# A change to a kernel

A Trainium2 kernel in raw Bass. Each change is traced through the code before it is run; then its result is given, and at the end why.

## The inputs

From the reference program:

~~~python
D_MODEL = 1024
BATCH = 1
SEQ = 256
DEPTH = 2
CHUNK = 64
Q_BLOCK = 128
N_A_LAYERS = DEPTH // 2
N_B_LAYERS = DEPTH - N_A_LAYERS
SSM_GROUP = 16
SSM_GROUPS = D_MODEL // SSM_GROUP
SSM_STATE = 64
DT_MIN = 0.001
DT_MAX = 0.1
N_HEADS = 16
QK_NOPE_DIM = 64
QK_ROPE_DIM = 32
V_HEAD_DIM = 64
Q_LORA_RANK = 256
KV_LORA_RANK = 256
ROPE_THETA = 10000.0
ATTN_SCALE = 1.0 / math.sqrt(QK_NOPE_DIM + QK_ROPE_DIM)
D_FF = ((8 * D_MODEL + 3 * 256 - 1) // (3 * 256)) * 256
EPS = 1e-6
HEAD_DIM = 64
MEM_LEN = 256
MEM_HEADS = 4
MEM_W = MEM_HEADS * HEAD_DIM
MIX_W = D_MODEL
BR_W = MIX_W - MEM_W
A_HEADS = BR_W // HEAD_DIM
B_HEADS = BR_W // (2 * HEAD_DIM)
LORA_W = 64
LORA_A = 64
N_A = DEPTH // 2
N_B = DEPTH - N_A
A_SHIFT = 3 * BR_W + LORA_W + LORA_A
A_IN = A_SHIFT + BR_W + 2 * MEM_W
B_IN = 2 * BR_W + 2 * MEM_W
NORM_EPS = 1e-6
LNX_EPS = 64e-5
_drawn_inputs = setup_inputs
def setup_inputs(seed=0):
    out = dict(first_inputs(seed))
    for name, value in second_inputs(seed + 1).items():
        if name != "x":
            out[name + "_2"] = value
    return out
def setup_inputs(seed=0):
    import zlib
    import numpy as np
    out = dict(_drawn_inputs(seed))
    spreads = {}
    factors = {'norm1_g': 7.839,
     'norm2_g': 2.709,
     's5_lam_re': 200.0,
     's5_b_glu': 8.0,
     'kv_ada_b': 3.423,
     'kv_norm_g': 8.0,
     'kv_a_norm_g': 8.0,
     'k_nope_norm_g': 8.0,
     'k_rope_norm_g': 8.0,
     'mla_q_norm_g': 8.0,
     'mla_q_nope_norm_g': 8.0,
     'mla_q_rope_norm_g': 8.0,
     'mem_norm_2': 8.0,
     'a_lnx_b_2': 22.008,
     'b_lam_k1_2': 25.53,
     'post_norm_2': 2.799,
     'a_w2_2': 8.0,
     'a_a0_2': 8.0,
     'a_a2_2': 3.308,
     'a_k_k_2': 8.0,
     'a_k_a_2': 8.0,
     'a_r_k_2': 2.908,
     'a_lnx_w_2': 8.0,
     'kv_norm_2': 8.0,
     'b_lam_q2_2': 2.921,
     'b_lam_k2_2': 32.109,
     'b_subln_2': 22.161}
    for name, (base, spread) in spreads.items():
        noise = np.random.default_rng([zlib.crc32(name.encode()), seed]).standard_normal(out[name].shape)
        drawn = base * np.exp(spread * noise) if base else spread * noise
        out[name] = __import__('jax').numpy.asarray(drawn.astype(out[name].dtype))
    for name, factor in factors.items():
        out[name] = (out[name] * factor).astype(out[name].dtype)
    return out
~~~

## The kernel

This version passes the check below. Parts that the changes do not touch are left out, as marked.

~~~python
from contextlib import ExitStack
import math
import numpy as np
import concourse.bass as bass
from concourse import mybir
F32 = mybir.dt.float32
I32 = mybir.dt.int32
ALU = mybir.AluOpType
ACT = mybir.ActivationFunctionType
AX_X = mybir.AxisListType.X
P = 128
T = 256
D = 1024
# ... lines 14 to 23 left out
H1, DN, DR, DV = 16, 64, 32, 64
DQK = DN + DR
# ... lines 26 to 36 left out
HB = 6
# ... lines 38 to 42 left out
SLOTS = 6
# ... lines 44 to 63 left out
def shape_constants():
# ... lines 65 to 95 left out
    for l in range(6):
        b = 1 << l
        hi, lo = t[None, :], row[:, None]
# ... lines 99 to 102 left out
    bias = np.zeros((P, HB, 2, T), np.float32)
# ... lines 104 to 136 left out
def blocks_kernel(nc, a, constants, out):
    ctx = ExitStack()
    with ctx:
# ... lines 140 to 156 left out
        psum = ctx.enter_context(nc.psum_tensor("psum", [P, 8, 512], F32))
        sems = {}
        def done(name):
            if name not in sems:
                sems[name] = ctx.enter_context(nc.semaphore(name))
            return sems[name]
# ... lines 163 to 169 left out
        use = {}
# ... lines 171 to 174 left out
            def step(self):
                self.n += 1
                self.last = (done(self.name), self.n)
                return done(self.name), 1
            def signals(self, name):
                made[name] = made.get(name, 0) + 1
                self.last = (done(name), made[name])
                return done(name), 1
            def empties(self, key):
                b, n = use[key]
                self.last = (emptied[b], n)
                return emptied[b], 1
        def next_bank(key, pool="a"):
            b = POOLS[pool][turns[pool] % len(POOLS[pool])]
            turns[pool] += 1
            n = bank_uses[b]
            bank_uses[b] += 1
            use[key] = (b, n + 1)
            return emptied[b], n
        def fills(key):
            return filled[use[key][0]], 1
        def filled_at(key):
            b, n = use[key]
            return filled[b], n
        def emptied_at(key):
            b, n = use[key]
            return emptied[b], n
        def bank_of(key):
            return psum[:, use[key][0], :]
# ... lines 204 to 208 left out
        ident, ones, half = con("ident"), con("ones"), con("half")
# ... lines 210 to 319 left out
        v1 = m1(2 * D).rearrange("p (b n) -> p b n", n=D)
        HEADS_AT = m1.o
        qh = m1(H1 * T).rearrange("p (h t) -> p h t", t=T)
        kh = m1(H1 * T).rearrange("p (h t) -> p h t", t=T)
        k_sq = kh[:, :, :].rearrange("p h t -> p (h t)")[:, 0:2 * H1 * DN].rearrange("p (b h n) -> p b h n", b=2, n=DN)
        q_sq = qh[:, :, :].rearrange("p h t -> p (h t)")[:, 0:2 * H1 * DQK].rearrange("p (b h n) -> p b h n", b=2, n=DQK)
        o1 = m1(KC * T).rearrange("p (k t) -> p k t", t=T)
# ... lines 327 to 333 left out
        pslots = m1(SLOTS * T).rearrange("p (i t) -> p i t", t=T)
        tslots = m1(4 * T).rearrange("p (i t) -> p i t", t=T)
        soft = m1(3 * 32).rearrange("p (m u) -> p m u", u=32)
# ... lines 337 to 395 left out
        both = f2(SLOTS * 2 * T).rearrange("p (s c t) -> p s c t", c=2, t=T)
# ... lines 397 to 403 left out
        def head(u):
            h = u // 2
            return slice(h % 2 * HD, h % 2 * HD + HD), h // 2, slice(u % 2 * P, u % 2 * P + P)
        def memory(l):
# ... lines 408 to 415 left out
                return mixT[l][r, NBR + c, t]
            return Attention(
                f"memory{l}", 2 * MW // HD, query, key, lambda u: T,
                lambda u, kb: v_mem[l][:, kb, u // 2 * HD:u // 2 * HD + HD], dst, lambda u: (u // 2 % 2 * HD, HD),
                (pslots2, tslots2, soft2))
        UPDATES = [None, ("dn", 0), ("wo1",), ("dn", 1)]
        class Attention:
            def __init__(self, name, n, query, key, keys, value, dst, width, buffers):
# ... lines 424 to 437 stand in the diff
            rows_ = w.rearrange("(k p) n -> p k n", p=P)
            for i in order or range((n_cols + 255) // 256):
                m = min(256, n_cols - 256 * i)
                weights.append((rows_[:, :, 256 * i:256 * i + m], (rows_.shape[1], m), (*name, i)))
        def swiglu_weights(l):
            wg, wu = [a[x][l].rearrange("(k p) n -> p k n", p=P) for x in ("ffn_w_gate", "ffn_w_up")]
            wd = a["ffn_w_down"][l].rearrange("(j k p) n -> j p k n", k=2, p=P)
            for j in range(NDN + 1):
# ... lines 446 to 463 left out
        for i in range(2):
            weights.append((a["mla_w_uq"][0].rearrange("(k p) n -> p k n", p=P)[:, :, i * 8 * DQK:(i + 1) * 8 * DQK],
                            (2, 8 * DQK), ("q1", i, 1, 1)))
# ... lines 467 to 479 left out
        place, turn, before = [], [], []
        for i, (_, _, key) in enumerate(weights):
# ... lines 482 to 498 left out
        def _(eng):
            pe = Program("tensor")
            def mm(dst, w, x, first=True, last=True):
                return eng.matmul(dst, w, x, start=first, stop=last)
# ... lines 503 to 506 left out
            def vector_columns(i, pool):
                eng.wait_ge(done(f"vectors{i}_landed"), 16 * VEC_LOADS[i])
                eng.wait_ge(*next_bank(("vec", i), pool))
                eng.transpose(bank_of(("vec", i))[:, 0:VEC_N[i]], rows[0:VEC_N[i], i * P:(i + 1) * P],
                              ident[0:VEC_N[i], 0:VEC_N[i]]).then_inc(*fills(("vec", i)))
# ... lines 512 to 601 left out
            def kernel_columns(i):
# ... lines 603 to 606 left out
                eng.matmul(ps, ident[0:P5, :], skip[:, i * 512:(i + 1) * 512], start=True, stop=False,
                           skip_group_check=True)
                for x in range(4):
                    last = eng.matmul(ps[:, x * P:(x + 1) * P], kern[:, 4 * i + x, :], ident, start=False, stop=True,
                                      skip_group_check=True)
# ... lines 612 to 665 left out
            def own_inputs(kh, r):
                eng.wait_ge(*next_bank(("y5", kh, r), "b"))
                for x in range(4):
                    for k4 in range(4):
                        g = 32 * kh + 8 * k4 + 2 * x + r
                        eng.matmul(y5_at(kh, r, k4, x), U[:, g, :], toep4[:, :, g, :], start=x == 0, stop=False,
                                   skip_group_check=True)
# ... lines 673 to 680 left out
            def state_outputs(b):
                eng.wait_ge(done("states_ready"), 1)
                eng.wait_ge(done("ca_ready"), 2 * (b + 1) + (BJ - 2 if b else 0))
                kh = b // 2
# ... lines 685 to 730 left out
            for i in range(2, 4):
                eng.wait_ge(*emptied_at(("gt", i)))
# ... lines 733 to 814 left out
            def attend(at, steps=None):
                def scores(u):
                    key = ("s", at.name, u)
                    eng.wait_ge(*next_bank(key))
                    ps = bank_of(key)
                    mm(ps[:, 0:at.keys(u)], at.query(u), at.key(u)).then_inc(*fills(key))
                def transposes(u):
                    key = ("pt", at.name, u)
                    eng.wait_ge(done("prob_" + at.name), u + 1)
                    eng.wait_ge(*next_bank(key, "b"))
                    ps = bank_of(key).rearrange("p (b q) -> p b q", q=P)
                    for kb in range(at.keys(u) // P):
                        last = eng.transpose(ps[:, kb, :], at.pslots[:, u % SLOTS, kb * P:(kb + 1) * P], ident)
                    last.then_inc(*fills(key))
                def values(u):
                    key = ("o", at.name, u)
                    eng.wait_ge(*emptied_at(("pt", at.name, u)))
                    eng.wait_ge(*next_bank(key, "b"))
                    ps = bank_of(key)
                    r, m = at.width(u)
                    nb = at.keys(u) // P
                    for kb in range(nb):
                        last = mm(ps[r:r + m, 0:P], at.value(u, kb), at.tslots[:, u % 4, kb * P:(kb + 1) * P],
                                  kb == 0, kb == nb - 1)
                    last.then_inc(*fills(key))
                for u in steps or range(at.n + LAG + 1):
                    if u < at.n:
                        scores(u)
                    if LAG <= u < at.n + LAG:
                        transposes(u - LAG)
                    if u > LAG:
                        values(u - LAG - 1)
# ... lines 847 to 906 left out
            for i, (name, src) in enumerate((("ckvT", "kva"), ("cqT", "cqt"))):
# ... lines 908 to 911 left out
                for b in range(2):
                    eng.wait_ge(*emptied_at((src, b)))
                    for k in range(2):
                        last = eng.transpose(ps[:, k, b, :], latent_tok[i][:, b, k * P:(k + 1) * P], ident)
                last.then_inc(*fills(name))
            eng.wait_ge(*emptied_at("ckvT"))
            for name, x, width, pool in (("kv", latent[0], 4 * P, "a"), ("q1", latent[1], 4 * DQK, "b")):
# ... lines 919 to 944 left out
            for name, x, pool in (("kT1", k_tok1, "s"), ("qT1", q_tok1, "b")):
                for b in range(2):
                    eng.wait_ge(done(name + "_ready"), b + 1)
                    for g in range(H1 // 4):
# ... lines 949 to 951 left out
                        for h in range(4):
                            last = eng.transpose(ps[0:DQK, h, :], x[:, b, 4 * g + h, :], ident)
                        last.then_inc(*fills(key))
                        if name == "kT1":
                            v_mem_part(4 * b + g)
            keep_warm(3)
            for name in ("kT1", "qT1"):
# ... lines 959 to 966 stand in the diff
            keep_warm(7)
            project("a_in", hT3, A_IN, ready=("h_scaled", 4 * KC), order=A_ORDER[0:4])
            eng.wait_ge(done("w2_landed"), 32)
            eng.wait_ge(done("tanh_ready"), 1)
            for i in range(NBR // 2):
                if i == NBR // 2 - 1:
                    project("a_in", hT3, A_IN, order=A_ORDER[4:5])
# ... lines 974 to 1134 left out
            for i in range(4):
# ... lines 1136 to 1139 left out
                for j in range(2):
                    for k in range(KC) if i > 1 else range(NBR):
                        if i == 0 and j == 0:
                            eng.wait_ge(done("mixed"), KC - NBR + k + 1)
                        last = eng.matmul(ps[:, j, :], out0[i][0][:, k, j * P:(j + 1) * P], mixT[0][:, k, :],
                                          start=(i > 1 and j == 0 and k == 0), stop=(k == (KC if i > 1 else NBR) - 1),
                                          skip_group_check=True)
# ... lines 1147 to 1237 left out
        def _(sp):
# ... lines 1239 to 1246 left out
            def load_vectors(tiles):
                for name, (tile, r, n) in VEC_AT.items():
                    if tile in tiles:
                        src, width = vector_source(name)
                        sp.dma_start(rows[r:r + n, tile * P:tile * P + width], src)\
                          .then_inc(done(f"vectors{tile}_landed"), 16)
            for dst, src in ((lam_rows[:, 0, :], a["s5_lam_re"][0].rearrange("(j r) n -> j (r n)", r=2)),
                             (lam_rows[:, 1, :], a["s5_lam_im"][0].rearrange("(j r) n -> j (r n)", r=2)),
                             (lam_rows[:, 2, 0:2], a["s5_log_dt"][0].rearrange("(j r) -> j r", r=2))):
                sp.dma_start(dst, src).then_inc(done("poles_landed"), 16)
            for m, x in enumerate(("s5_b_re", "s5_b_im")):
                sp.dma_start(raw[m * J5:(m + 1) * J5, :], a[x][0].rearrange("(j r) n q -> j (r n q)", r=2))\
                  .then_inc(done("b_landed"), 16)
            sp.wait_ge(done("rows_clear"), 1)
            load_vectors((0,))
            for m, x in enumerate(("s5_c_re", "s5_c_im")):
                dst = raw[(2 + m) * J5:(3 + m) * J5, :].rearrange("j (q r n) -> j q r n", r=2, n=N5)
                for r in range(2):
                    sp.dma_start(dst[:, :, r, :], a[x][0].rearrange("(j r) q n -> j r q n", r=2)[:, r])\
                      .then_inc(done("c_landed"), 16)
            groups = [a["norm1_g"][0], a["ada_b"][0, 0:D], a["ada_b"][0, D:2 * D], a["s5_d"][0]]
            for m, x in enumerate(groups):
                sp.dma_start(group_rows[:, m, :], x.rearrange("(g q) -> g q", q=P5)).then_inc(done("groups_landed"), 16)
            x4 = a["x"][0].rearrange("(c s) (k n) -> k c s n", s=L5, k=4)
            for k in range(4):
                sp.dma_start(xC_in[32 * k:32 * k + 32, :, :], x4[k]).then_inc(done("xc_landed"), 16)
            sp.dma_start(xN, a["x"][0].rearrange("(b p) d -> p b d", p=P)).then_inc(done("x_landed"), 16)
            load_vectors((1, 2))
            def load(i):
                if before[i] is not None:
                    key = weights[before[i]][2]
                    if key[0] == "down":
                        sp.wait_ge(done("down_used"), (NDN - 1) * key[1] + key[2] + 1)
                    else:
# ... lines 1281 to 1287 stand in the diff
            for t in range(L5 - 1):
                n = P5 * (t + 1)
                sp.dma_start(toep[P - n:P, t, :], toep[0:n, L5 - 1, :]).then_inc(done("toeplitz_landed"), 16)
            for i in range(RING):
                held = max(x for x in range(WIDE) if x % (ARING + RING) == ARING + i)
                sp.wait_ge(*ada_taken(held))
                load(i)
            for i in range(WIDE + ARING, EARLY):
                sp.wait_ge(*ada_taken(i - ARING))
                sp.dma_start(early_slots[i % ARING], ada_source[i]).then_inc(done(f"ada_beside{i % ARING}_landed"), 16)
            for i in range(RING, len(weights)):
                load(i)
            for i in range(4):
                sp.wait_ge(done("result_ready"), i + 1)
                sp.dma_start(out[0][i // 2 * P:(i // 2 + 1) * P, i % 2 * 512:i % 2 * 512 + 512],
                             out_rows[:, i // 2, i % 2 * 512:i % 2 * 512 + 512]).then_inc(done("out_written"), 16)
            sp.wait_ge(done("out_written"), 16 * 4)
        @block.vector
        def _(eng):
# ... lines 1307 to 1310 left out
            def ts(dst, x, s1, s2, op0, op1=ALU.bypass):
                return V.tensor_scalar(dst, x, s1, s2, op0, op1)
# ... lines 1313 to 1315 left out
            def ada_panel():
# ... lines 1317 to 1322 left out
                if k == 0:
                    if blk > EARLY // KC:
                        eng.wait_ge(*filled_at(("row", blk - 1)))
                    ts(acc[:, :], w, c_act[:, 0:1], None, ALU.mult).then_inc(*v.signals("ada_used"))
# ... lines 1327 to 1329 left out
            def ada_bias(blk):
                to = ADA_ORDER[blk]
                name, at = ("ada_b", 16 * to) if to < 6 else ("kv_ada_b", 0)
                dst, bias = ada[:, to * 16:to * 16 + 16], cols(name, at, 16)
                if blk < EARLY // KC:
                    eng.wait_ge(*emptied_at(("ada", blk)))
                    tt(dst, dst, bias, ALU.add).then_inc(*v.step())
# ... lines 1337 to 1358 left out
            V.reciprocal(small[:, 13, :], small[:, 12, :]).then_inc(*v.step())
# ... lines 1360 to 1365 left out
            ts(small[:, 7, :], small[:, 6, :], 1.0 / TWO_PI, ROUND, ALU.mult, ALU.add).then_inc(*v.step())
            eng.wait_ge(*v.last)
            ts(small[:, 8, :], small[:, 7, :], -ROUND, None, ALU.add).then_inc(*v.step())
# ... lines 1369 to 1375 left out
            ts(small[:, 7, :], small[:, 6, :], math.pi / 2, None, ALU.add).then_inc(*v.step())
            eng.wait_ge(*v.last)
            ts(small[:, 8, :], small[:, 7, :], math.pi, -TWO_PI, ALU.is_gt, ALU.mult).then_inc(*v.step())
# ... lines 1379 to 1392 left out
            ts(small[:, 14, :], powr[:, 1, :], -1.0, None, ALU.add).then_inc(*v.step())
# ... lines 1394 to 1461 left out
            V.reciprocal(ss[:, 0, :], ss[:, 2, :]).then_inc(*v.signals("xc_rstd"))
# ... lines 1463 to 1468 left out
            tt(skip.rearrange("q (g p) -> q g p", p=P5), grp[0:P5, 3, :].unsqueeze(2).to_broadcast([P5, G5, P5]),
               ident[0:P5, 0:P5].unsqueeze(1).to_broadcast([P5, G5, P5]), ALU.mult).then_inc(*v.signals("skip_ready"))
# ... lines 1471 to 1484 left out
            ts(step4[:, 0, 1, :], powi[:, L5, :], -1.0, None, ALU.mult).then_inc(*v.step())
# ... lines 1486 to 1536 left out
            def inverse_root(key):
                eng.wait_ge(*emptied_at(key))
                V.reciprocal(rstd, stat[:, T:2 * T]).then_inc(*v.step())
# ... lines 1540 to 1574 left out
            def attend(at, steps=None):
                for u in steps or range(at.n + LAG + 1):
                    if u < at.n:
                        key = ("s", at.name, u)
                        eng.wait_ge(*filled_at(key))
                        V.tensor_reduce(at.soft[:, 0, u:u + 1], bank_of(key)[:, 0:at.keys(u)], AX_X, ALU.max, negate=True)\
                            .then_inc(*v.signals("max_" + at.name))
                    if 1 <= u <= at.n:
                        w = u - 1
                        eng.wait_ge(*emptied_at(("s", at.name, w)))
                        V.reciprocal(at.soft[:, 2, w:w + 1], at.soft[:, 1, w:w + 1]).then_inc(*v.step())
                        eng.wait_ge(*v.last)
                        x = at.pslots[:, w % SLOTS, 0:at.keys(w)]
                        ts(x, x, at.soft[:, 2, w:w + 1], None, ALU.mult).then_inc(*v.signals("prob_" + at.name))
                    if u > LAG:
                        w = u - LAG - 1
                        eng.wait_ge(*filled_at(("o", at.name, w)))
                        ps = bank_of(("o", at.name, w))
                        r, m = at.width(w)
                        V.tensor_copy(at.dst(w), ps[r:r + m, 0:P]).then_inc(*v.empties(("o", at.name, w)))
# ... lines 1595 to 1616 left out
            for b in range(2):
                ts(angle[:, 0, b, :], con("inv_freq"), pos_f[:, b:b + 1], None, ALU.mult).then_inc(*v.step())
            ang = [angle[:, i, :, :] for i in range(3)]
            eng.wait_ge(*v.last)
            ts(ang[1], ang[0], 1.0 / TWO_PI, ROUND, ALU.mult, ALU.add).then_inc(*v.step())
            eng.wait_ge(*v.last)
            ts(ang[1], ang[1], -ROUND, None, ALU.add).then_inc(*v.step())
# ... lines 1624 to 1627 left out
            ts(ang[0], ang[0], math.pi * (1 - 1e-7), -math.pi * (1 - 1e-7), ALU.min, ALU.max).then_inc(*v.step())
            eng.wait_ge(*v.last)
            ts(ang[1], ang[0], math.pi / 2, None, ALU.add).then_inc(*v.step())
            eng.wait_ge(*v.last)
            ts(ang[2], ang[1], math.pi, -TWO_PI, ALU.is_gt, ALU.mult).then_inc(*v.step())
# ... lines 1633 to 1643 left out
            V.reciprocal(latent_ss[:, 0, :], latent_ss[:, 2, :]).then_inc(*v.signals("latent_rstd"))
# ... lines 1645 to 1665 left out
            for b in range(2):
                turn(krope_tok[:, b:b + 1, :], 1, b)
                V.tensor_copy(k_tok1[:, b, :, DN:], krope_tok[:, b:b + 1, :].to_broadcast([P, H1, DR]))\
                    .then_inc(*v.step())
            for hh in range(2):
                for b in range(2):
                    hs = slice(8 * hh, 8 * hh + 8)
                    eng.wait_ge(*emptied_at(("kv", hh, b, 1)))
                    V.tensor_reduce(head_ss[:, 0, b, hs], k_sq[:, b, hs, :], AX_X, ALU.add).then_inc(*v.step())
            eng.wait_ge(*v.last)
            ts(head_ss[:, 1, :, 0:H1], head_ss[:, 0, :, 0:H1], 1.0 / DN, EPS, ALU.mult, ALU.add)\
                .then_inc(*v.signals("k1_mean"))
            eng.wait_ge(done("k1_root"), 1)
            V.reciprocal(head_ss[:, 0, :, 0:H1], head_ss[:, 2, :, 0:H1]).then_inc(*v.step())
            for b in range(2):
                x = k_tok1[:, b, :, 0:DN]
                eng.wait_ge(*v.last)
                tt(x, x, head_ss[:, 0, b, 0:H1].unsqueeze(2).to_broadcast([P, H1, DN]), ALU.mult).then_inc(*v.step())
                eng.wait_ge(*v.last)
                tt(x, x, over_tokens(gain_rows[:, 0, 0:DN], H1), ALU.mult).then_inc(*v.signals("kT1_ready"))
            ts(gain_rows[:, 1, :], gain_rows[:, 1, :], SCALE1, None, ALU.mult).then_inc(*v.step())
            for hh in range(2):
                for b in range(2):
                    hs = slice(8 * hh, 8 * hh + 8)
                    eng.wait_ge(*emptied_at(("q1", hh, b, 1)))
                    for at, lo, hi in ((H1, 0, DN), (2 * H1, DN, DQK)):
                        V.tensor_reduce(head_ss[:, 0, b, at + 8 * hh:at + 8 * hh + 8], q_sq[:, b, hs, lo:hi], AX_X, ALU.add)\
                            .then_inc(*v.step())
            eng.wait_ge(*v.last)
            for at, n in ((H1, DN), (2 * H1, DR)):
                ts(head_ss[:, 1, :, at:at + H1], head_ss[:, 0, :, at:at + H1], 1.0 / n, EPS, ALU.mult, ALU.add)\
                    .then_inc(*v.signals("q1_mean"))
            eng.wait_ge(done("q1_root"), 1)
            V.reciprocal(head_ss[:, 0, :, H1:], head_ss[:, 2, :, H1:]).then_inc(*v.step())
            eng.wait_ge(*v.last)
            for b in range(2):
                for at, lo, hi in ((H1, 0, DN), (2 * H1, DN, DQK)):
                    x = q_tok1[:, b, :, lo:hi]
                    tt(x, x, head_ss[:, 0, b, at:at + H1].unsqueeze(2).to_broadcast([P, H1, hi - lo]), ALU.mult)\
                        .then_inc(*v.step())
                eng.wait_ge(*v.last)
                x = q_tok1[:, b, :, :]
                tt(x, x, over_tokens(gain_rows[:, 1, :], H1), ALU.mult).then_inc(*v.step())
                eng.wait_ge(*v.last)
                turn(q_tok1[:, b, :, DN:], H1, b, "qT1_ready")
            for g in range(H1 // 4):
                key = ("qT1", 1, g)
# ... lines 1713 to 1719 stand in the diff
                eng.wait_ge(*filled_at(("wo1", c // 2)))
                ps = bank_of(("wo1", c // 2)).rearrange("p (m t) -> p m t", t=T)
                stt(xT3[:, c, :], ps[:, c % 2, :], ada_cols(1, 2)[:, c:c + 1], xT3[:, c, :], ALU.mult, ALU.add)\
                    .then_inc(*(v.empties(("wo1", c // 2)) if c % 2 else v.step()))
                if c % 2:
                    eng.wait_ge(*v.last)
                    ts(raw_h[:, c, 0:T], xT3[:, c, :], g[:, c:c + 1], None, ALU.mult).then_inc(*v.signals("raw_ready1"))
# ... lines 1727 to 1731 left out
            ts(keep, cols("a_shift_mu_2", 0, 19), -1.0, 1.0, ALU.mult, ALU.add).then_inc(*v.step())
            keep_k = columns2[:, 19:25]
            ts(keep_k, cols("a_k_a_2", 0, 6), -1.0, 1.0, ALU.mult, ALU.add).then_inc(*v.step())
# ... lines 1735 to 1752 left out
            for c in range(NBR):
                ts(kk7[:, c, :], k7[:, c, :], col("a_k_k_2", c), None, ALU.mult).then_inc(*v.step())
# ... lines 1755 to 1764 left out
            for c in range(NBR):
                ts(grown7[:, c, :], a7[:, c, :], col("a_k_a_2", c), keep_k[:, c:c + 1], ALU.mult, ALU.add)\
                    .then_inc(*v.step())
            for i in range(3):
# ... lines 1769 to 1771 left out
                ts(flat(tmp7[:, 2 * i:2 * i + 2, :]), ps, 1e-12, None, ALU.max).then_inc(*v.empties(key))
# ... lines 1773 to 1775 left out
            V.reciprocal(flat(tmp7), flat(tmp7)).then_inc(*v.step())
# ... lines 1777 to 1815 left out
            for l in range(1, 6):
                for g in range(NU // 8):
                    us = slice(8 * g, 8 * g + 8)
                    pair = [(key, x) for key, x in (("lx", x7), ("ly", y7)) if not (key == "lx" and l == 5)]
# ... lines 1820 to 1834 left out
            def gated_gain(cs):
                for c in cs:
                    ts(kk_gain[:, c, :], gateT[:, c, :], col("a_lnx_w_2", c), None, ALU.mult).then_inc(*v.step())
# ... lines 1838 to 1870 left out
            ts(stat[h12, 0:T], bank_of("var7")[h12, 0:T], 1.0 / HD, LNX_EPS, ALU.mult, ALU.add).then_inc(*v.empties("var7"))
            eng.wait_ge(done("y7_root"), 1)
            V.reciprocal(rstd[h12], stat[h12, T:2 * T]).then_inc(*v.signals("y7_rstd"))
# ... lines 1874 to 1894 left out
            ts(subln, col("b_subln_2", 0), 1.0 - LAM_INIT, None, ALU.mult).then_inc(*v.step())
# ... lines 1896 to 1907 left out
            ts(minus_lam, minus_lam, -LAM_INIT, None, ALU.add).then_inc(*v.step())
            eng.wait_ge(done("alibi_landed"), 16)
            def diff_steps(steps):
                for u in steps:
# ... lines 1912 to 1925 left out
                    if 1 <= u <= ND:
# ... lines 1927 to 1929 left out
                        V.reciprocal(soft2[:, 2:4, u], sums2[:, 0:2, u]).then_inc(*v.step())
# ... lines 1931 to 1933 left out
                        ts(x[:, 0], x[:, 0], soft2[:, 2, u:u + 1], None, ALU.mult).then_inc(*v.step())
# ... lines 1935 to 1943 left out
            ts(stat[0:HB, 0:T], bank_of("sub")[0:HB, 0:T], 1.0 / P, EPS, ALU.mult, ALU.add).then_inc(*v.empties("sub"))
            eng.wait_ge(done("sub_root"), 1)
            V.reciprocal(rstd[0:HB], stat[0:HB, T:2 * T]).then_inc(*v.signals("sub_rstd"))
# ... lines 1947 to 1974 left out
        def _(eng):
            s = Program("scalar")
            def act(dst, x, f, **k):
                return eng.activation(dst, x, f, **k)
# ... lines 1979 to 1995 left out
            for h in range(2):
# ... lines 1997 to 2002 left out
                act(ct[:, :, :, qs], ps, ACT.Copy).then_inc(*s.empties(key))
# ... lines 2004 to 2010 left out
            def take_row(blk, row):
                eng.wait_ge(*filled_at(("row", blk)))
                act(row, bank_of(("row", blk)), ACT.Copy).then_inc(*s.empties(("row", blk)))
# ... lines 2014 to 2018 left out
            def take_inputs(b):
                for i in range(2):
                    for h in range(2):
# ... lines 2022 to 2024 left out
                        act(wT[b % 2][:, 4 * h:4 * h + 4, i, :], bank_of(("w", b, i, h)).rearrange("p (j n) -> p j n", n=P),
                            ACT.Copy).then_inc(*s.empties(("w", b, i, h)))
            def take_chunks(b):
                eng.wait_ge(*filled_at(("bu", b)))
                ps = bank_of(("bu", b)).rearrange("p (j i c) -> p c i j", j=BJ, i=2)
                act(BU[:, :, :, b * BJ:(b + 1) * BJ], ps[:, 0:C5 - 1], ACT.Copy).then_inc(*s.empties(("bu", b)))
# ... lines 2031 to 2044 left out
            def take_gelu_columns(i):
                key, h = ("gt", i), i // 2
                eng.wait_ge(*filled_at(key))
                act(hT[:, 4 * h * T:4 * (h + 1) * T].rearrange("p (k c t) -> p t k c", c=C5, t=L5)[:, 4 * (i % 2):4 * (i % 2) + 4],
                    bank_of(key).rearrange("p (t k c) -> p t k c", t=4, k=4), ACT.Copy).then_inc(*s.empties(key))
# ... lines 2050 to 2056 left out
            for i in range(4):
                eng.wait_ge(*filled_at(("U", i)))
                ps = bank_of(("U", i)).rearrange("p (x k c) -> p x k c", x=4, k=4)
                act(U_out[:, 4 * i:4 * i + 4], ps, ACT.Copy).then_inc(*s.empties(("U", i)))
            take_inputs(1)
            take_kernel(0)
            for i in range(4):
                eng.wait_ge(*filled_at(("xT", i)))
                ps = bank_of(("xT", i))
                act(xT[:, i * 512:(i + 1) * 512], ps, ACT.Copy).then_inc(*s.empties(("xT", i)))
# ... lines 2067 to 2092 left out
            def squares(r):
                for pair in range(4):
                    if r == 0:
                        eng.wait_ge(done("x_ready"), 2 * (pair + 1))
                    elif r >= len(UPDATES):
                        eng.wait_ge(done("post_added"), KC * (r - len(UPDATES)) + 2 * (pair + 1))
                    else:
                        key = UPDATES[r]
                        eng.wait_ge(*emptied_at((*key, pair)))
                    if r == 2:
                        act(raw_h[:, 2 * pair, 0:T], xT3[:, 2 * pair, :], ACT.Identity,
                            scale=gains[:, 2 * pair:2 * pair + 1]).then_inc(*s.signals("raw_ready0"))
# ... lines 2105 to 2126 left out
            def attend(at, steps=None):
                for u in steps or range(at.n + LAG):
                    if u < at.n:
                        eng.wait_ge(done("max_" + at.name), u + 1)
                        if u >= SLOTS:
                            eng.wait_ge(*filled_at(("pt", at.name, u - SLOTS)))
                        key = ("s", at.name, u)
                        act(at.pslots[:, u % SLOTS, 0:at.keys(u)], bank_of(key)[:, 0:at.keys(u)], ACT.Exp,
                            bias=at.soft[:, 0, u:u + 1], accum_out=at.soft[:, 1, u:u + 1]).then_inc(*s.empties(key))
                    if LAG <= u < at.n + LAG:
                        w = u - LAG
                        eng.wait_ge(*filled_at(("pt", at.name, w)))
                        ps = bank_of(("pt", at.name, w))
                        if w >= 4:
                            eng.wait_ge(*filled_at(("o", at.name, w - 4)))
                        act(at.tslots[:, w % 4, 0:at.keys(w)], ps[:, 0:at.keys(w)], ACT.Copy)\
                            .then_inc(*s.empties(("pt", at.name, w)))
# ... lines 2144 to 2157 left out
            for m, names in enumerate((("k_nope_norm_g", "k_rope_norm_g"), ("mla_q_nope_norm_g", "mla_q_rope_norm_g"))):
                for name, lo, hi in zip(names, (0, DN), (DN, DQK)):
                    x = a[name] if m == 0 else a[name][0]
                    eng.dma_start(gain_rows[:, m, lo:hi], x.partition_broadcast(P)).then_inc(done("gain_rows_landed"), 16)
# ... lines 2162 to 2189 left out
            def memory_kv(l):
                for dst, key, scale in ((k_mem[l], ("k_mem", l, 0), HD ** -0.5), (v_mem[l], ("v_mem", l, 0), 1.0)):
                    eng.wait_ge(*filled_at(key))
                    act(flat(dst), bank_of(key), ACT.Copy, scale=scale).then_inc(*s.empties(key))
# ... lines 2194 to 2200 left out
            for hh in range(2):
                for b in range(2):
                    for n in range(2):
                        key, hs = ("kv", hh, b, n), slice(8 * hh + 4 * n, 8 * hh + 4 * n + 4)
# ... lines 2205 to 2207 left out
                        act(k_tok1[:, b, hs, 0:DN], ps[:, :, 0:DN], ACT.Copy).then_inc(*s.step())
                        act(v1[:, b, :].rearrange("p (h n) -> p h n", n=DV)[:, hs, :], ps[:, :, DN:], ACT.Copy)\
                            .then_inc(*s.empties(key))
            for hh in range(2):
                for b in range(2):
                    for n in range(2):
                        key, hs = ("q1", hh, b, n), slice(8 * hh + 4 * n, 8 * hh + 4 * n + 4)
                        eng.wait_ge(*filled_at(key))
                        ps = bank_of(key)[:, 0:4 * DQK].rearrange("p (h n) -> p h n", n=DQK)
                        act(q_sq[:, b, hs, :], ps, ACT.Square).then_inc(*s.step())
                        act(q_tok1[:, b, hs, :], ps, ACT.Copy).then_inc(*s.empties(key))
                if hh == 0:
                    eng.wait_ge(done("k1_mean"), 1)
                    act(head_ss[:, 2, :, 0:H1], head_ss[:, 1, :, 0:H1], ACT.Sqrt).then_inc(*s.signals("k1_root"))
            eng.wait_ge(done("q1_mean"), 2)
            act(head_ss[:, 2, :, H1:], head_ss[:, 1, :, H1:], ACT.Sqrt).then_inc(*s.signals("q1_root"))
            eng.wait_ge(*filled_at(("k_mem", 1, 0)))
            act(flat(k_mem[1]), bank_of(("k_mem", 1, 0)), ACT.Copy, scale=HD ** -0.5).then_inc(*s.empties(("k_mem", 1, 0)))
            for x, at in ((qh, CONST_HIDDEN), (kh, CONST_HIDDEN + T)):
                eng.dma_start(x[DQK:DQK + 2], constants[0:2, at:at + T].unsqueeze(1).to_broadcast([2, H1, T]))\
                   .then_inc(done("hidden_landed"), 16)
            for b in range(2):
                for g in range(H1 // 4):
                    key = ("kT1", b, g)
                    eng.wait_ge(*filled_at(key))
                    ps = bank_of(key).rearrange("p (h t) -> p h t", t=P)
                    act(kh[0:DQK, 4 * g:4 * g + 4, b * P:(b + 1) * P], ps[0:DQK], ACT.Copy).then_inc(*s.empties(key))
            for g in range(H1 // 4):
                key = ("qT1", 0, g)
                eng.wait_ge(*filled_at(key))
                ps = bank_of(key).rearrange("p (h t) -> p h t", t=P)
# ... lines 2239 to 2245 stand in the diff
            swiglu(1)
            squares(3)
            for r, x in ((0, "a_w2_2"), (64, "a_a2_2")):
                eng.dma_start(w2a2[r:r + 64, :], a[x][0]).then_inc(done("w2_landed"), 16)
            eng.dma_start(masks7, constants[:, CONST_MASK:CONST_ALIBI]).then_inc(done("masks7_landed"), 16)
            root(("ms", 4))
            eng.wait_ge(done("shift_clear"), 1)
# ... lines 2253 to 2274 left out
            for i in range(NBR // 2):
                for key, bias, dst in ((("decay", i), "a_w0_2", sig7), (("rate", i), "a_a0_2", a7)):
                    eng.wait_ge(*filled_at(key))
                    ps = bank_of(key).rearrange("p (m t) -> p m t", t=T)
                    for m in range(2):
                        act(dst[:, 2 * i + m, :], ps[:, m, :], ACT.Sigmoid, bias=col(bias, 2 * i + m))\
# ... lines 2281 to 2287 left out
            act(flat(grow7), flat(cum7), ACT.Exp, scale=math.exp(-0.5)).then_inc(*s.signals("exp7"))
            eng.wait_ge(*s.last)
            act(flat(cum7), flat(cum7), ACT.Exp, scale=-math.exp(-0.5)).then_inc(*s.signals("exp7"))
            act(flat(at7), flat(at7), ACT.Exp, scale=-math.exp(-0.5)).then_inc(*s.signals("exp7"))
            shift_panels(A_ORDER[8:10])
            for i in A_ORDER[10:]:
                eng.wait_ge(*filled_at(("a_in", i)))
                for c in (2 * i, 2 * i + 1):
                    if c in (25, 26):
                        ps = bank_of(("a_in", i))[:, c % 2 * T:(c % 2 + 1) * T]
                        act(q_mem[:, c - 25, :], ps, ACT.Copy).then_inc(*(s.empties(("a_in", i)) if c % 2 else s.step()))
                    elif c < A_IN // P:
                        gate(c)
            for name, dst in (("b_tok", b_tok), ("k_tok", k_tok), ("v_tok", v_tok)):
                for g in range(3):
# ... lines 2303 to 2305 left out
                    act(flat(dst[:, 8 * g:8 * g + 8, :]), ps, ACT.Copy).then_inc(*s.empties(key))
            for l in range(1, 6):
                for g in range(3):
# ... lines 2309 to 2311 left out
                    act(flat(lt_t7[:, 8 * g:8 * g + 8, :]), ps, ACT.Copy).then_inc(*s.empties(key))
            for c in range(NCR):
                for name, dst in (("rhs", rhs7), ("sa", sa7)):
                    eng.wait_ge(*filled_at((name, c)))
                    ps = bank_of((name, c))
                    act(flat(dst), ps[:, 0:NBR * CR], ACT.Copy).then_inc(*s.empties((name, c)))
# ... lines 2318 to 2320 left out
                act(yT7[:, :, c * CR:(c + 1) * CR], ps, ACT.Copy).then_inc(*s.empties(("y7", c)))
# ... lines 2322 to 2328 left out
            def output(l):
                for i in range(4):
# ... lines 2331 to 2334 left out
                    act(flat(yP[:, 2 * i:2 * i + 2, :]), ps, ACT.Copy).then_inc(*s.empties(key))
                root(("ms_out", l))
            output(0)
            for pair in range(4):
                eng.wait_ge(done("post_added"), 2 * (pair + 1))
# ... lines 2340 to 2349 left out
            act(flat(kT[:, 4:6, :]), bank_of(("k_sh", 2)), ACT.Copy).then_inc(*s.empties(("k_sh", 2)))
            for i in range(3):
                eng.wait_ge(*filled_at(("v_sh", i)))
                ps = bank_of(("v_sh", i)).rearrange("p (b n) -> p b n", n=256)
                act(v_sh[:, :, i * 256:(i + 1) * 256], ps, ACT.Copy).then_inc(*s.empties(("v_sh", i)))
            def take_panel(i):
# ... lines 2356 to 2359 left out
                act(flat(dst), bank_of(key), ACT.Copy).then_inc(*s.empties(key))
# ... lines 2361 to 2364 left out
            act(columns2[:, 34:36], ps[:, 0:2], ACT.Exp).then_inc(*s.empties("lam2"))
            def diff_steps(steps):
                for u in steps:
# ... lines 2368 to 2373 left out
                    if LAG <= u < ND + LAG:
# ... lines 2375 to 2380 left out
                        act(tslots2[:, w % 4, 0:n], ps[:, 0:n], ACT.Copy).then_inc(*s.empties(("dpt", w)))
# ... lines 2382 to 2405 left out
            for i in range(4):
# ... lines 2407 to 2410 left out
                for b in range(2):
                    at = (2 * i + b) % 4 * 256
                    act(row_sq[:, at:at + 256], ps[:, b * 256:(b + 1) * 256], ACT.Square,
                        accum_out=row_ss[:, b, i:i + 1]).then_inc(*s.signals("row_squares"))
            eng.wait_ge(done("row_sums"), 1)
            act(row_rms[:, 1, :], row_rms[:, 0, :], ACT.Sqrt, bias=eps_column, scale=1.0 / D).then_inc(*s.signals("row_root"))
# ... lines 2417 to 2459 left out
~~~

## The check

Each version is built for the chip and then run in the instruction-level simulator with its race detector on. The run must end, and the outputs must be finite and agree with the reference within bounds. A version can fail by a data race, a semaphore race, a deadlock, NaN or inf, wrong values, a read of memory that it has not written, or a refusal by the build. The simulator fills memory that was never written with NaN and refuses most reads of bytes that still belong to an earlier tile.

## Change 1, to the kernel above

~~~diff
--- before.py
+++ after.py
@@ -424,14 +424,9 @@
                 self.pslots, self.tslots, self.soft = buffers
                 self.name, self.n, self.query, self.key, self.keys = name, n, query, key, keys
                 self.value, self.dst, self.width = value, dst, width
-        mla = Attention(
-            "mla", 2 * H1,
-            lambda u: qh[0:DQK + 2, u // 2, (u % 2) * P:(u % 2 + 1) * P],
-            lambda u: kh[0:DQK + 2, u // 2, 0:P * (u % 2 + 1)],
-            lambda u: P * (u % 2 + 1),
-            lambda u, kb: v1[:, kb, (u // 2) * DV:(u // 2 + 1) * DV],
-            lambda u: o1[(u // 2 % 2) * DV:(u // 2 % 2 + 1) * DV, u // 4, (u % 2) * P:(u % 2 + 1) * P],
-            lambda u: ((u // 2 % 2) * DV, DV), (pslots, tslots, soft))
+        HEAD_LAG = 2
+        head_p = pslots.rearrange("p i t -> p (i t)").rearrange("p (i t) -> p i t", t=3 * P)
+        head_t = tslots.rearrange("p i t -> p (i t)")[:, 0:6 * P].rearrange("p (i t) -> p i t", t=3 * P)
         taken = [0]
         weights = []
         def in_columns(name, w, n_cols, order=None):
@@ -959,8 +954,33 @@
                 for g in range(H1 // 4):
                     eng.wait_ge(*emptied_at((name, 1, g)))
             eng.wait_ge(done("hidden_landed"), 32)
-            attend(mla)
-            eng.wait_ge(*emptied_at(("o", "mla", mla.n - 1)))
+            for t in range(H1 + HEAD_LAG + 1):
+                if t < H1:
+                    eng.wait_ge(*next_bank(("s1", t)))
+                    ps = bank_of(("s1", t))
+                    mm(ps[:, 0:P], qh[0:DQK + 2, t, 0:P], kh[0:DQK + 2, t, 0:P])
+                    mm(ps[:, P:3 * P], qh[0:DQK + 2, t, P:T], kh[0:DQK + 2, t, :]).then_inc(*fills(("s1", t)))
+                if HEAD_LAG <= t < H1 + HEAD_LAG:
+                    h = t - HEAD_LAG
+                    eng.wait_ge(done("prob_mla"), 2 * h + 2)
+                    eng.wait_ge(*next_bank(("pt1", h), "b"))
+                    ps = bank_of(("pt1", h)).rearrange("p (x q) -> p x q", q=P)
+                    for x in range(3):
+                        last = eng.transpose(ps[:, x, :], head_p[:, h % 4, x * P:(x + 1) * P], ident)
+                    last.then_inc(*fills(("pt1", h)))
+                if t > HEAD_LAG:
+                    h = t - HEAD_LAG - 1
+                    r = slice(h % 2 * DV, h % 2 * DV + DV)
+                    eng.wait_ge(*emptied_at(("pt1", h)))
+                    if h % 2 == 0:
+                        eng.wait_ge(*next_bank(("o1", h // 2), "b"))
+                    ps = bank_of(("o1", h // 2))
+                    eng.matmul(ps[r, 0:T], v1[:, 0, h * DV:(h + 1) * DV], head_t[:, h % 2, 0:T],
+                               start=True, stop=False, skip_group_check=True)
+                    last = eng.matmul(ps[r, P:T], v1[:, 1, h * DV:(h + 1) * DV], head_t[:, h % 2, T:3 * P],
+                                      start=False, stop=True, skip_group_check=True)
+                    last.then_inc(*(fills(("o1", h // 2)) if h % 2 else pe.signals("even_values")))
+            eng.wait_ge(*emptied_at(("o1", H1 // 2 - 1)))
             project("wo1", o1, D)
             swiglu(1, 3 * KC, lambda j: None)
             mean_square(("ms", 4), KC, sq3, "squares", lambda k: 4 * 3 + k // 2 + 1)
@@ -1281,7 +1301,7 @@
                         sp.wait_ge(*filled_at(key))
                 if place[i] >= RING:
                     key = weights[i][2]
-                    sp.wait_ge(*filled_at(("gt", 3) if key[1] == 0 else ("s", "mla", mla.n - 1)))
+                    sp.wait_ge(*filled_at(("gt", 3) if key[1] == 0 else ("s1", H1 - 1)))
                 sp.dma_start(slot(i), weights[i][0]).then_inc(panel_landed[place[i]], 16)
             for i in range(2):
                 sp.wait_ge(*emptied_at(("kernT", i)))
@@ -1713,7 +1733,25 @@
                 eng.wait_ge(*filled_at(key))
                 ps = bank_of(key).rearrange("p (h t) -> p h t", t=P)
                 V.tensor_copy(qh[0:DQK, 4 * g:4 * g + 4, P:2 * P], ps[0:DQK]).then_inc(*v.empties(key))
-            attend(mla)
+            for t in range(H1 + HEAD_LAG + 1):
+                if t < H1:
+                    eng.wait_ge(*filled_at(("s1", t)))
+                    ps = bank_of(("s1", t))
+                    for u, lo, hi in ((2 * t, 0, P), (2 * t + 1, P, 3 * P)):
+                        V.tensor_reduce(soft[:, 0, u:u + 1], ps[:, lo:hi], AX_X, ALU.max, negate=True)\
+                            .then_inc(*v.signals("max_mla"))
+                if 1 <= t <= H1:
+                    h = t - 1
+                    eng.wait_ge(*emptied_at(("s1", h)))
+                    V.reciprocal(soft[:, 2, 2 * h:2 * h + 2], soft[:, 1, 2 * h:2 * h + 2]).then_inc(*v.step())
+                    eng.wait_ge(*v.last)
+                    for u, lo, hi in ((2 * h, 0, P), (2 * h + 1, P, 3 * P)):
+                        x = head_p[:, h % 4, lo:hi]
+                        ts(x, x, soft[:, 2, u:u + 1], None, ALU.mult).then_inc(*v.signals("prob_mla"))
+                if t > HEAD_LAG and (t - HEAD_LAG - 1) % 2:
+                    pair = (t - HEAD_LAG - 1) // 2
+                    eng.wait_ge(*filled_at(("o1", pair)))
+                    V.tensor_copy(o1[:, pair, :], bank_of(("o1", pair))[:, 0:T]).then_inc(*v.empties(("o1", pair)))
             g = modulation(0, 1, 4, cols("norm2_g", KC, KC))
             V.tensor_copy(raw_h[:, :, T], ada_cols(1, 3)).then_inc(*v.signals("raw_shift"))
             for c in range(KC):
@@ -2239,7 +2277,20 @@
                 act(qh[0:DQK, 4 * g:4 * g + 4, 0:P], ps[0:DQK], ACT.Copy).then_inc(*s.empties(key))
             eng.wait_ge(*filled_at(("v_mem", 1, 0)))
             act(flat(v_mem[1]), bank_of(("v_mem", 1, 0)), ACT.Copy).then_inc(*s.empties(("v_mem", 1, 0)))
-            attend(mla)
+            for t in range(H1 + HEAD_LAG):
+                if t < H1:
+                    if t >= 4:
+                        eng.wait_ge(*filled_at(("pt1", t - 4)))
+                    for u, lo, hi in ((2 * t, 0, P), (2 * t + 1, P, 3 * P)):
+                        eng.wait_ge(done("max_mla"), u + 1)
+                        act(head_p[:, t % 4, lo:hi], bank_of(("s1", t))[:, lo:hi], ACT.Exp, bias=soft[:, 0, u:u + 1],
+                            accum_out=soft[:, 1, u:u + 1]).then_inc(*(s.empties(("s1", t)) if lo else s.step()))
+                if t >= HEAD_LAG:
+                    h = t - HEAD_LAG
+                    eng.wait_ge(*filled_at(("pt1", h)))
+                    if h >= 2:
+                        eng.wait_ge(*(filled_at(("o1", h // 2 - 1)) if h % 2 else (done("even_values"), h // 2)))
+                    act(head_t[:, h % 2, :], bank_of(("pt1", h))[:, 0:3 * P], ACT.Copy).then_inc(*s.empties(("pt1", h)))
             squares(2)
             root(("ms", 3))
             shift(hT3, 1, 3, 3 * KC)
~~~

### Trace

1. The hunks, in order.
 - The `mla` Attention object goes. `head_p` views `pslots` (6·256 = 1536 columns) as 4 × 384, and `head_t` views 768 of the 1024 `tslots` columns as 2 × 384.
 - Tensor: a per-head loop uses banks `("s1", t)`, `("pt1", h)` and `("o1", h // 2)` and the new semaphore `even_values`.
 - Sync: late weight slots wait on `("s1", H1 - 1)` filled.
 - Vector: per head, two maxima, one reciprocal of two columns and two scalings; per pair of heads, one copy into `o1`.
 - Scalar: per head, two Exp, then one copy of 384 columns into `head_t`.

2. Shapes and layout. Head `t` puts q0·k0 in columns 0:128 and q1·(k0,k1) in 128:384 of one bank, 1536 of 2048 bytes. Transposes x = 0, 1, 2 give (k0,q0), (k0,q1), (k1,q1). Value block 0 multiplies `head_t[:, h % 2, 0:T]` into columns 0:256 and value block 1 multiplies `T:3 * P` into `P:T`. Block 0 of the queries therefore sees only key block 0, as `keys` = `P * (u % 2 + 1)` gave before. The destination `o1[:, pair, :]` has head 2p on partitions 0–63 and head 2p+1 on 64–127, matching the old `dst`. The layout is right.

3. Do the accumulate bits survive two heads in one `o1` bank? The Trainium skill (PSUM) states that a starting matmul clears bits over the bank in the 32-partition quadrants that it writes. The even head covers quadrants 0–1 and the odd head 2–3, so neither clears the other. Within a head, `start=True` sets columns 0:256 and the later `start=False` adds at 128:256. In `s1`, the second `start=True` clears bits, not data, and nothing accumulates there. Values hold.

4. Slot reuse in `head_p`. At t = 4 scalar writes slot 0 after `filled_at(("pt1", 0))`, the increment on head 0's last transpose; t = 15 waits for head 11, same slot 3. Vector's scaling of head 0 preceded `prob_mla` ≥ 2, which those transposes awaited. For the last head, `2 * h + 2` = 32 and the vector gives 16·2 = 32 signals. This closes.

5. Slot reuse in `head_t`. Head 2 waits for `even_values` ≥ 1, raised by head 0's second value matmul. Head 3 waits for `filled_at(("o1", 0))`, raised by head 1's. Head 14 needs 7, and heads 0, 2, ..., 12 give 7. Head 15 needs pair 6, filled by head 13. The counts match the readers of each slot.

6. Can the loops lock? At tensor t = 4: scores 4, then transposes of head 2 need `prob_mla` ≥ 6, given by vector at t = 3; values of head 1 need `emptied_at(("pt1", 1))`, given by scalar at t = 3. Scalar at t = 4 copies head 2 after `even_values` ≥ 1, raised at tensor t = 3. Vector at t = 4 waits for pair 0, filled at tensor t = 4. Between opening and filling a pair only one other pool "b" bank is taken, so two banks suffice; the `POOLS` definition is left out. At t = 18 vector copies pair 7, after tensor's values of head 15. No cycle appears.

7. Vector and its neighbours. The reciprocal waits for `emptied_at(("s1", h))`, raised by the second Exp, and reads both sums. The first Exp's sum carries only `s.step()`; the Trainium skill (TensorE) calls ACT strict FIFO, and the second Exp comes later on that queue. Both scalings come after `eng.wait_ge(*v.last)` on the reciprocal. Each scaling reads head data whose Exp precedes the same release.

8. Sync: the second score matmul of head 15 is the last reader of `qh` and `kh`, and it carries `fills(("s1", 15))`. The old wait named the last score too, so late panels are still held until scores end.

9. Who touches bank `("s1", t)` at the same time? Vector issues, for u = 2t and 2t+1, `V.tensor_reduce(soft[:, 0, u:u + 1], ps[:, lo:hi], ...)` with `v.signals("max_mla")` after each. Scalar runs, per u, `eng.wait_ge(done("max_mla"), u + 1)` and then Exp of `bank_of(("s1", t))[:, lo:hi]`.
 For t = 0: the first reduction reads columns 0:128 and raises `max_mla` to 1. Scalar is released at 1 and begins reading columns 0:128 of that bank. Vector's next instruction is the reduction of columns 128:384 of the same bank, on the same 128 partitions. Only `max_mla` ≥ 2 marks its end, and the first Exp does not wait for 2.
 For t = 7 the first Exp waits for 15 while reduction 16 runs; for t = 15 it waits for 31 while reduction 32 runs. The second Exp is safe, since 2t+2 marks both reductions done.

10. Does any line order the first Exp against the second reduction? Vector has no wait between its two reductions, and scalar has none beyond `u + 1`. Bytes are disjoint and both accesses read PSUM. The Trainium skill (PSUM) nevertheless says that two different engines on one bank and quadrant at once raise `PSUM_COLLISION`, ScalarE-read against VectorE-read included, even at disjoint columns, with mostly wrong data for the readers. In the removed code each unit had its own bank: `max_` u+1 followed the only reduction of that bank, so its Exp never met vector there. Merging two units into one bank removed that separation. The overlap is the expected schedule, since the reduction of 256 columns starts as the release is given.

11. Other bank meetings. `pt1` is read by scalar only, after its fill. `o1` is read by vector only, after the odd head's fill, which follows both heads' matmuls. `s1` is refilled only after the second Exp. No second conflict is seen.

12. Weighing. Layout, accumulation, slot reuse and progress all hold. The one fault is the pair of unordered accesses to each `s1` bank, repeated for 16 heads and first met at t = 0. It remains open whether the simulator counts a read against a read in one bank as a conflict; if not, nothing else found would stop the version. The forecast is a data race of the PSUM bank kind.

Verdict before the run: it fails with a data race (chance of passing: 34 in 100).

### Result

The version failed with a data race.

~~~text
PsumBankConflict: PSUM bank conflict (core 0): Activation READ(psum) and the earlier DVE READ(psum) both use PSUM bank 0, partitions 0-31, and nothing orders them: the earlier instruction is DVE instruction #397 and engine Activation is only synchronized with DVE instructions through #396.
Prior Instruction I-6679 : DVE TensorReduce out=[dt.float32@arena_set+28855:[[30168, 128], [1, 1]]] in=[dt.float32@psum_set+128:[[4096, 128], [1, 256]]] op=AluOpType.max axis=AxisListType.X negate=True  update:S[max_mla]++1
Current Instruction I-8049 : ACT Activation wait:S[max_mla]>=1 out=[dt.float32@arena_set+26294:[[30168, 128], [1, 128]], dt.float32@arena_set+28886:[[30168, 128], [1, 1]]] in=[dt.float32@psum_set:[[4096, 128], [1, 128]], dt.float32@arena_set+28854:[[30168, 128], [1, 1]], 1, 0] func=ActivationFunctionType.Exp  update:S[scalar_step]++1
~~~

## Trying a fix

Steps 9 and 10 found this fault. DVE #397, the reduction at `psum_set+128` over 256 columns, is unordered against the Exp on bank 0, whose `S[max_mla]>=1` covers only #396. The Exp has to await both reductions, count `2 * t + 2`; the separate per-head bank can stay.

~~~diff
--- before.py
+++ after.py
@@ -2283,5 +2283,5 @@
                         eng.wait_ge(*filled_at(("pt1", t - 4)))
                     for u, lo, hi in ((2 * t, 0, P), (2 * t + 1, P, 3 * P)):
-                        eng.wait_ge(done("max_mla"), u + 1)
+                        eng.wait_ge(done("max_mla"), 2 * t + 2)
                         act(head_p[:, t % 4, lo:hi], bank_of(("s1", t))[:, lo:hi], ACT.Exp, bias=soft[:, 0, u:u + 1],
                             accum_out=soft[:, 1, u:u + 1]).then_inc(*(s.empties(("s1", t)) if lo else s.step()))
~~~

Both Exp of head t now start after both reductions of its bank, for counts 2 to 32. Vector raises both maxima before it waits for any Exp of the previous head, so the later release closes no cycle. The bank is refilled only after the second Exp. What remains is a fault that the early stop hid, in left-out pools or in the slot views; the counts of `even_values`, `pt1` and `o1` agree when recounted. Chance of passing: 88 in 100.

The patched version passed the check.

The run confirms that the patched version passes; the patched version was not run on a chip. The patch cures the fault: both reads of the bank by vector now come before the first Exp of the head. It gives up the overlap of that Exp with the second reduction, and the wait before the second Exp is now redundant. No other mend was tried, such as a bank for each unit or a single signal after both reductions, and no hunk was tested alone.

## Why change 1 failed

The PSUM page of the Trainium skill decides the case by bank and quadrant, whichever columns are touched and even when both accesses read. In the passing kernel `key = ("s", at.name, u)` gave each unit its own bank with one reduction, so the wait for `u + 1` covered it. A chip would be at risk too, since the page measured this pairing; this kernel on a chip is not run.

The trace in hindsight. Steps 9 and 10 decided it, and they hold. The doubt in step 12, whether a read against a read counts, is settled: the checker reports exactly that. Step 6 rested on the `POOLS` definition, which is left out, so the bank supply for pool "b" was assumed. The pass of the patched version, which differs in one wait, supports its reading that no cycle exists. The trace named no second fault, and the run showed none.

To carry over. When two units of work are merged into one PSUM bank, recheck each per-unit semaphore threshold: it must cover each earlier access by the other engine to that bank in the same 32-partition quadrants that nothing else orders, reads of disjoint columns included.
